# A change to a kernel

A Trainium2 kernel in Tile for eight cores. Each change is traced through the code before it is run; then its result is given, and at the end why.

## The inputs

From the reference program:

~~~python
D_MODEL = 1024
BATCH = 1
SEQ = 1024
DEPTH = 1
CHUNK = 64
N_META = 16
Q_BLOCK = 128
EPS = 1e-6
NEG_INF = -1e30
ROPE_BASE = 10000.0
FOX_HEADS = 8
FOX_HEAD_DIM = D_MODEL // (2 * FOX_HEADS)
FOX_WIDTH = FOX_HEADS * FOX_HEAD_DIM
MLA_HEADS = 8
MLA_NOPE_DIM = 64
MLA_ROPE_DIM = 32
MLA_V_DIM = D_MODEL // (2 * MLA_HEADS)
MLA_Q_RANK = D_MODEL // 4
MLA_KV_RANK = D_MODEL // 8
MLA_QK_DIM = MLA_NOPE_DIM + MLA_ROPE_DIM
MLA_WIDTH = MLA_HEADS * MLA_V_DIM
D_MIX = FOX_WIDTH + MLA_WIDTH
IN_SPLITS = (FOX_WIDTH, FOX_WIDTH, FOX_WIDTH, FOX_HEADS, FOX_WIDTH,
             MLA_Q_RANK, MLA_KV_RANK, MLA_ROPE_DIM, MLA_WIDTH)
D_IN = sum(IN_SPLITS)
kernel_name = "hybrid_fox_mla_parallel_heads"
_drawn_inputs = setup_float32
def setup_float32(seed: int = 0) -> dict:
    key = jax.random.key(0)
    ks = jax.random.split(key, 14)
    n = jax.random.normal
    f32 = jnp.float32
    return {
        "x": n(ks[0], (BATCH, SEQ, D_MODEL), f32),
        "meta": n(ks[1], (N_META, D_MODEL), f32),
        "norm_pre": 1.0 + 0.05 * n(ks[2], (DEPTH, D_MODEL), f32),
        "norm_post": 1.0 + 0.05 * n(ks[3], (DEPTH, D_MODEL), f32),
        "w_in": n(ks[4], (DEPTH, D_MODEL, D_IN), f32) * D_MODEL ** -0.5,
        "b_f": 2.0 + 0.5 * n(ks[5], (DEPTH, FOX_HEADS), f32),
        "q_norm": 1.0 + 0.05 * n(ks[6], (DEPTH, MLA_Q_RANK), f32),
        "w_uq": n(ks[7], (DEPTH, MLA_Q_RANK, MLA_HEADS * MLA_QK_DIM), f32) * MLA_Q_RANK ** -0.5,
        "kv_norm": 1.0 + 0.05 * n(ks[8], (DEPTH, MLA_KV_RANK), f32),
        "w_ukv": n(ks[9], (DEPTH, MLA_KV_RANK, MLA_HEADS * (MLA_NOPE_DIM + MLA_V_DIM)), f32) * MLA_KV_RANK ** -0.5,
        "w_out": n(ks[10], (DEPTH, D_MIX, D_MODEL), f32) * D_MIX ** -0.5,
    }
def setup_float32(seed=0):
    import zlib
    import numpy as np
    out = dict(_drawn_inputs(seed))
    spreads = {}
    factors = {'q_norm': 5.054, 'kv_norm': 3.14}
    for name, (base, spread) in spreads.items():
        noise = np.random.default_rng([zlib.crc32(name.encode()), seed]).standard_normal(out[name].shape)
        drawn = base * np.exp(spread * noise) if base else spread * noise
        out[name] = __import__('jax').numpy.asarray(drawn.astype(out[name].dtype))
    for name, factor in factors.items():
        out[name] = (out[name] * factor).astype(out[name].dtype)
    return out
def setup_inputs():
    return {k: jnp.asarray(v).astype(jnp.bfloat16) for k, v in setup_float32(0).items()}
~~~

## The kernel

This version passes the check below.

~~~python
import numpy as np
import ml_dtypes
from concourse import mybir
import concourse.bass as bass
from concourse.masks import make_identity
from concourse.libnrt import PhysicalAddress
from concourse import replica_groups as rgs
BF = mybir.dt.bfloat16
F32 = mybir.dt.float32
A = mybir.AluOpType
AF = mybir.ActivationFunctionType
X = mybir.AxisListType.X
PSUM = bass.MemoryType.PSUM
NEG = -1e30
EPS = 1e-6
def input_shard_spec():
    return {}
def _consts():
    p = np.arange(128)
    bf = ml_dtypes.bfloat16
    triS = np.where(p[None, :] > p[:, None], NEG, 0.0)
    triT = triS.T
    mlaS = np.where((p[None, :] >= 64) & (p[:, None] < 64), NEG, 0.0)
    mlaT = mlaS.T
    upper = (p[:, None] <= p[None, :])
    group = ((p[:, None] % 32) == (p[None, :] % 32))
    metacol = (p < 16)[:, None]
    cb = np.concatenate([triS, triT, mlaS, mlaT, upper, group, metacol], axis=1).astype(bf)
    pos = np.concatenate([np.arange(1024) + 16, np.minimum(p, 15)]).astype(np.float32)
    inv = np.float32(10000.0) ** (-np.arange(0, 32, 2, dtype=np.float32) / np.float32(32))
    ang = pos[:, None] * inv[None, :].astype(np.float32)
    rope = np.concatenate([np.cos(ang), np.sin(ang)], axis=1).astype(np.float32)
    return cb, rope
def kernel(tc, ins, outs):
    nc = tc.nc
    cb_np, rope_np = _consts()
    ALL = [list(range(8))]
    x = ins["x"][0]
    w_in = ins["w_in"][0].rearrange("(k p) c -> p k c", p=128)
    nc.scalar.preload_act_table_set("natural_log_exp_and_others")
    with tc.tile_pool(name="sb", bufs=1) as pool, \
            tc.tile_pool(name="rot", bufs=3) as rot, \
            tc.tile_pool(name="pp", bufs=1, space=PSUM) as pp, \
            tc.manual_schedule():
        def bank(tag, bufs, dt=F32, n=512):
            return pp.tile([128, n], dt, name=tag, tag=tag, bufs=bufs)
        def col(ap, n):
            return ap.rearrange("p (k o) -> p k o", o=1).broadcast_to([128, ap.shape[1], n])
        junkw = pool.tile([128, 512], BF, name="junkw")
        nc.vector.memset(junkw[:].bitcast(F32), 0.0)
        xT = pool.tile([128, 8, 1024], BF, name="xT")
        xTm = pool.tile([128, 8, 128], BF, name="xTm")
        g8 = pool.tile([8, 128], BF, name="g8")
        nc.sync.dma_start(out=g8[:], in_=ins["norm_pre"][0].rearrange("(k p) -> k p", p=128))
        def load_x(t0, t1):
            nc.sync.dma_start_transpose(out=xT[:, :, 128 * t0:128 * t1], in_=x[128 * t0:128 * t1, :])
        load_x(0, 1)
        ident_t = pool.tile([128, 128], BF, name="ident")
        make_identity(nc, ident_t[:])
        ident = ident_t[:]
        apid = nc.scalar.partition_id()
        dpid = nc.vector.partition_id()
        gpid = nc.gpsimd.partition_id()
        wqk_raw = pool.tile([128, 8, 128], BF, name="wqk_raw")
        wn_raw = pool.tile([128, 8, 193], BF, name="wn_raw")
        def load_w(eng, i, dst, off, n=64):
            eng.dma_start(out=dst, in_=w_in[:, :, bass.ds(i * n + off, n)])
        load_w(nc.scalar, apid, wqk_raw[:, :, 0:64], 0)
        load_w(nc.scalar, apid, wqk_raw[:, :, 64:128], 512)
        load_w(nc.scalar, apid, wn_raw[:, :, 0:64], 1024)
        load_x(1, 2)
        pid = nc.sync.partition_id()
        load_w(nc.gpsimd, gpid, wn_raw[:, :, 64:65], 1536, 1)
        load_x(2, 3)
        load_x(3, 4)
        nc.vector.memset(xTm[:].bitcast(F32), 0.0)
        nc.sync.dma_start_transpose(out=xTm[:, :, 0:16], in_=ins["meta"][:, :])
        load_x(4, 6)
        load_x(6, 8)
        wlat = pool.tile([128, 8, 416], BF, name="wlat")
        nc.sync.dma_start(out=wlat[:], in_=w_in[:, :, 2056:2472])
        cb_d = nc.inline_tensor(cb_np)
        cb = pool.tile([128, 769], BF, name="cb")
        nc.sync.dma_start(out=cb[:], in_=cb_d[:, :])
        triS, triT, mlaS, mlaT = (cb[:, 128 * n:128 * n + 128] for n in range(4))
        bfb = pool.tile([128, 1], BF, name="bfb")
        nc.sync.dma_start(out=bfb[:], in_=ins["b_f"][0:1, bass.ds(pid, 1)].partition_broadcast(128))
        norms = pool.tile([128, 3], BF, name="norms")
        nc.sync.dma_start(out=norms[:, 0:2], in_=ins["q_norm"][0].rearrange("(k p) -> p k", p=128))
        nc.sync.dma_start(out=norms[:, 2:3], in_=ins["kv_norm"][0].rearrange("(k p) -> p k", p=128))
        rope_d = nc.inline_tensor(rope_np)
        rope_own = pool.tile([128, 32], F32, name="rope_own")
        nc.sync.dma_start(out=rope_own[:], in_=rope_d[bass.ds(pid * 128, 128), :])
        rope_meta = pool.tile([128, 32], F32, name="rope_meta")
        nc.sync.dma_start(out=rope_meta[:], in_=rope_d[1024:1152, :])
        wuq = pool.tile([128, 2, 768], BF, name="wuq")
        nc.sync.dma_start(out=wuq[:], in_=ins["w_uq"][0].rearrange("(k p) c -> p k c", p=128))
        wukv = pool.tile([128, 1024], BF, name="wukv")
        nc.sync.dma_start(out=wukv[:], in_=ins["w_ukv"][0])
        load_w(nc.sync, pid, wn_raw[:, :, 65:129], 1544)
        load_w(nc.sync, pid, wn_raw[:, :, 129:193], 2472)
        wukv_own = pool.tile([128, 128], BF, name="wukv_own")
        nc.sync.dma_start(out=wukv_own[:], in_=ins["w_ukv"][0][:, bass.ds(pid * 128, 128)])
        wout = pool.tile([128, 8, 1024], BF, name="wout")
        gpost = pool.tile([128, 256], BF, name="gpost")
        xres = pool.tile([128, 4, 256], BF, name="xres")
        def late_loads():
            for n in range(2):
                nc.sync.dma_start(out=wout[64 * n:64 * n + 64, :, :],
                                  in_=ins["w_out"][0][512 * n:512 * n + 512, :].rearrange("(r p) c -> p r c", p=64))
            xv = x.rearrange("(q t) d -> t q d", q=4)
            for g in range(4):
                nc.sync.dma_start(out=gpost[32 * g:32 * g + 32, :],
                                  in_=ins["norm_post"][0, 256 * g:256 * g + 256].partition_broadcast(32))
                nc.sync.dma_start(out=xres[32 * g:32 * g + 32, :, :],
                                  in_=xv[bass.ds(pid * 32, 32), :, 256 * g:256 * g + 256])
        eps = pool.tile([128, 1], F32, name="eps")
        nc.vector.memset(eps[:], EPS)
        onec = pool.tile([128, 1], BF, name="onec")
        nc.vector.memset(onec[:], 1.0)
        one32 = pool.tile([128, 1], F32, name="one32")
        nc.vector.memset(one32[:], 1.0)
        ones9 = pool.tile([128, 9], F32, name="ones9")
        nc.vector.memset(ones9[:], 1.0)
        gps0 = pp.tile([128, 8], BF, name="gps0", tag="C", bufs=1)
        nc.tensor.transpose(gps0[:], g8[:], ident_t[0:8, 0:8])
        gpre = pool.tile([128, 8], BF, name="gpre")
        nc.vector.tensor_copy(gpre[:], gps0[:])
        metaG = pool.tile([128, 8, 128], BF, name="metaG")
        pay = pool.tile([128, 8, 322], BF, name="pay")
        qT = pool.tile([128, 1024], BF, name="qT")
        kT = pool.tile([128, 1152], BF, name="kT")
        nc.gpsimd.memset(qT[64:128, :].bitcast(F32), 0.0)
        nc.gpsimd.memset(kT[64:128, :].bitcast(F32), 0.0)
        nc.gpsimd.memset(qT[64:67, :], 1.0)
        nc.gpsimd.memset(kT[96:97, 0:1040], 1.0)
        V = pool.tile([128, 9, 65], BF, name="V")
        nc.gpsimd.memset(V[:, 0:8, 64:65], 1.0)
        ones32 = pool.tile([128, 128], F32, name="ones32")
        nc.gpsimd.memset(ones32[:], 1.0)
        ones32 = ones32[:]
        mcol = {}
        for h in ("fox", "mla"):
            mcol[h] = pool.tile([128, 8, 3], F32, name=f"mcol_{h}")
            nc.gpsimd.memset(mcol[h][:], -3e38)
        kn = pool.tile([128, 8, 97], BF, name="kn")
        nc.gpsimd.memset(kn[:, :, 96:97], 1.0)
        nc.gpsimd.tensor_tensor(metaG[:], xTm[:], col(gpre[:], 128), A.mult)
        nc.gpsimd.memset(pay[:].bitcast(F32), 0.0)
        nc.gpsimd.memset(pay[:, :, 320:321], 1.0)
        ygs_t = [pool.tile([128, 8, 256], BF, name=f"yg{p}") for p in range(4)]
        for yg in ygs_t:
            nc.gpsimd.memset(yg[:].bitcast(F32), 0.0)
        upper_t = pool.tile([128, 257], F32, name="upper_t")
        upper, group, mcolmask = upper_t[:, 0:128], upper_t[:, 128:256], upper_t[:, 256:257]
        knm = pool.tile([128, 97], BF, name="knm")
        Vm = pool.tile([128, 65], BF, name="Vm")
        kTm = pool.tile([128, 128], BF, name="kTm")
        nc.gpsimd.memset(kTm[:].bitcast(F32), 0.0)
        norm32 = pool.tile([128, 3], F32, name="norm32")
        bf32 = pool.tile([128, 1], F32, name="bf32")
        negm = pool.tile([128, 9], F32, name="negm")
        nc.gpsimd.memset(negm[:, 1:9], -1.0)
        def late_setup():
            nc.gpsimd.tensor_copy(upper_t[:], cb[:, 512:769])
            for dst in (V[:, 8, 64:65], knm[:, 96:97], Vm[:, 64:65]):
                nc.gpsimd.tensor_copy(dst, mcolmask)
            nc.gpsimd.tensor_copy(norm32[:], norms[:])
            nc.gpsimd.tensor_copy(bf32[:], bfb[:])
            nc.gpsimd.tensor_scalar(negm[:, 0:1], mcolmask, -1.0, None, A.mult)
        wn = pool.tile([128, 8, 193], BF, name="wn")
        wqk = pool.tile([128, 8, 128], BF, name="wqk")
        nc.vector.scalar_tensor_tensor(wqk[:, :, 0:64], wqk_raw[:, :, 0:64], 0.125, col(gpre[:], 64), A.mult, A.mult)
        nc.vector.tensor_tensor(wqk[:, :, 64:128], wqk_raw[:, :, 64:128], col(gpre[:], 64), A.mult)
        def fold_wn(c0, c1):
            nc.vector.tensor_tensor(wn[:, :, c0:c1], wn_raw[:, :, c0:c1], col(gpre[:], c1 - c0), A.mult)
        def warm(n, w=512):
            ps = bank("B", 2)
            for _ in range(n):
                nc.tensor.matmul(ps[:, 0:w], lhsT=junkw[:, 0:128], rhs=junkw[:, 0:w], start=True, stop=True)
        r = pool.tile([128, 9], F32, name="r")
        rh = pool.tile([128, 9], BF, name="rh")
        rl = pool.tile([128, 9], BF, name="rl")
        z = pool.tile([128, 9], F32, name="z")
        rbs = pool.tile([128, 1152], F32, name="rbs")
        ssall = bank("O", 2)
        def blk(t):
            return xTm[:] if t == 8 else xT[:, :, 128 * t:128 * t + 128]
        def rstd(dst, src, n):
            nc.scalar.activation(dst, src, AF.Ln, bias=eps[:], scale=1.0 / n)
            nc.scalar.activation(dst, dst, AF.Exp, scale=-0.5)
        sqs, qkb, natb = {}, {}, {}
        def square(t, dve=False):
            sqs[t] = rot.tile([128, 8, 128], BF, name="sq", tag="sq", bufs=6)
            if dve:
                nc.vector.tensor_tensor(sqs[t][:], blk(t), blk(t), A.mult)
            else:
                nc.scalar.activation(sqs[t][:], blk(t), AF.Square)
        def qk_mm(t):
            if t % 2 == 0:
                qkb[t] = bank("A", 3)
            ps, src = qkb[t - t % 2], blk(t)
            for k in range(8):
                nc.tensor.matmul(ps[:, 128 * (t % 2):128 * (t % 2) + 128], lhsT=wqk[:, k, :], rhs=src[:, k, :],
                                 start=(k == 0), stop=(k == 7))
        def ss_mm(t):
            for k in range(8):
                nc.tensor.matmul(ssall[:, t:t + 1], lhsT=sqs[t][:, k, :], rhs=onec[:], start=(k == 0), stop=(k == 7))
        def r_of(t0, n):
            rr = r[:, t0:t0 + n]
            rstd(rr, ssall[:, t0:t0 + n], 1024)
            nc.vector.tensor_copy(rh[:, t0:t0 + n], rr)
            nc.vector.tensor_tensor(rl[:, t0:t0 + n], rr, rh[:, t0:t0 + n], A.subtract)
        nv = {}
        def natv(t):
            half, u = (1, t - 4) if t >= 4 else (0, t)
            if half not in nv:
                nv[half] = bank("B", 2)
            src = blk(t)
            for k in range(8):
                nc.tensor.matmul(nv[half][:, 65 * u:65 * u + 65], lhsT=src[:, k, :], rhs=wn[:, k, 0:65],
                                 start=(k == 0), stop=(k == 7))
        gb = {}
        def natg(t):
            if t % 4 == 0:
                gb[t // 4] = bank("A", 3)
            src, o = blk(t), 128 * (t % 4)
            for k in range(8):
                nc.tensor.matmul(gb[t // 4][:, o:o + 128], lhsT=src[:, k, :], rhs=wn[:, k, 65:193],
                                 start=(k == 0), stop=(k == 7))
        def evac_g(h):
            nc.vector.tensor_tensor(gates[h][:], gb[h][:].rearrange("p (b c) -> p b c", b=4),
                                    col(r[:, 4 * h:4 * h + 4], 128), A.mult)
        def rb_mm(t0, n):
            rb = bank("C", 1)
            for u in range(n):
                j = t0 + u
                o = rb[:, 128 * u:128 * u + 128]
                nc.tensor.matmul(o, lhsT=rh[:, j:j + 1].to_broadcast([128, 128]), rhs=ident, start=True, stop=False)
                nc.tensor.matmul(o, lhsT=rl[:, j:j + 1].to_broadcast([128, 128]), rhs=ident, start=False, stop=True)
            nc.scalar.copy(rbs[:, 128 * t0:128 * (t0 + n)], rb[:, 0:128 * n])
        def evac_z(half):
            t0, n = (4, 5) if half else (0, 4)
            src = nv[half][:, 0:65 * n].rearrange("p (b c) -> p b c", b=n)
            nc.vector.tensor_tensor(z[:, 1 + t0:5 + t0], src[:, 0:4, 64], r[:, t0:t0 + 4], A.mult)
            if half:
                nc.vector.tensor_tensor(z[:, 0:1], src[:, 4, 64:65], r[:, 8:9], A.mult)
        def evac_v(half):
            t0, n = (4, 5) if half else (0, 4)
            src = nv[half][:, 0:65 * n].rearrange("p (b c) -> p b c", b=n)
            nc.vector.tensor_tensor(V[:, t0:t0 + n, 0:64], src[:, :, 0:64], col(r[:, t0:t0 + n], 64), A.mult)
        def evac_qk(t0, n):
            c0, w = 128 * t0, 128 * n
            if t0 < 8:
                nc.vector.tensor_tensor(qT[0:64, c0:c0 + w], qkb[t0][0:64, 0:w], rbs[0:64, c0:c0 + w], A.mult)
            nc.vector.tensor_tensor(kT[0:64, c0:c0 + w], qkb[t0][64:128, 0:w], rbs[64:128, c0:c0 + w], A.mult)
        gates = [pool.tile([128, 4, 128], F32, name=f"gates{h}") for h in range(2)]
        gE = [pool.tile([128, 4, 128], F32, name=f"gE{h}") for h in range(2)]
        gs = [pool.tile([128, 4, 128], BF, name=f"gs{h}") for h in range(2)]
        def silu_a(h):
            nc.gpsimd.tensor_scalar(gE[h][:], gates[h][:], -1.0, 80.0, A.mult, A.min)
        def silu_b(h):
            nc.scalar.activation(gE[h][:], gE[h][:], AF.Exp)
            nc.gpsimd.tensor_scalar(gE[h][:], gE[h][:], 1.0, None, A.add)
        def silu_c(h):
            nc.vector.reciprocal(gE[h][:], gE[h][:])
            nc.gpsimd.tensor_tensor(gs[h][:], gates[h][:], gE[h][:], A.mult)
        nz = pool.tile([128, 9], F32, name="nz")
        lf = pool.tile([128, 9], F32, name="lf")
        pre = pool.tile([128, 9], F32, name="pre")
        ncum = pool.tile([128, 9], F32, name="ncum")
        n3 = pool.tile([128, 9, 3], BF, name="n3")
        def logf():
            nc.vector.tensor_scalar(z[:], z[:], bf32[:, 0:1], None, A.add)
            nc.vector.scalar_tensor_tensor(nz[:], z[:], -1.0, z[:], A.mult, A.min)
            nc.scalar.activation(nz[:], nz[:], AF.Exp)
            nc.scalar.activation(nz[:], nz[:], AF.Ln, bias=one32[:])
            nc.vector.scalar_tensor_tensor(lf[:], z[:], 0.0, nz[:], A.min, A.subtract)
            nc.vector.tensor_tensor(lf[:, 0:1], lf[:, 0:1], mcolmask, A.mult)
            nc.vector.memset(pre[:, 0:1], 0.0)
            nc.vector.tensor_tensor_scan(pre[:, 1:9], ones9[:, 0:8], lf[:, 0:8], 0.0, A.mult, A.add)
        def cum_mm():
          cps = bank("C", 1)
          nc.tensor.matmul(cps[:, 0:9], lhsT=upper, rhs=lf[:], start=True, stop=False)
          nc.tensor.matmul(cps[:, 0:9], lhsT=ones32, rhs=pre[:], start=False, stop=True)
          return cps
        def cum_parts(cps):
          nc.vector.tensor_tensor(n3[:, :, 0], cps[:, 0:9], negm[:], A.mult)
          nc.vector.tensor_tensor(ncum[:], cps[:, 0:9], negm[:], A.mult)
          nc.vector.tensor_tensor(n3[:, :, 1], ncum[:], n3[:, :, 0], A.subtract)
          nc.vector.tensor_tensor(ncum[:], ncum[:], n3[:, :, 0], A.subtract)
          nc.vector.tensor_tensor(n3[:, :, 2], ncum[:], n3[:, :, 1], A.subtract)
        def cum_rows(c):
            tiles = range(4 * c, min(9, 4 * c + 4))
            cr = bank("B", 2) if c < 2 else bank("C", 1)
            for u, j in enumerate(tiles):
                src = 0 if j == 8 else j + 1
                nc.tensor.matmul(cr[0:3, 128 * u:128 * u + 128], lhsT=n3[:, src, :], rhs=ident, start=True, stop=True)
            nn = 128 * len(tiles)
            if c == 1:
                nc.vector.tensor_copy(kT[64:67, 512 * c:512 * c + nn], cr[0:3, 0:nn])
            else:
                nc.scalar.copy(kT[64:67, 512 * c:512 * c + nn], cr[0:3, 0:nn])
        ownG = pool.tile([128, 8, 128], BF, name="ownG")
        rown = pool.tile([128, 1], F32, name="rown")
        qn = pool.tile([128, 8, 96], BF, name="qn")
        rp = pool.tile([128, 8, 64], F32, name="rp")
        e = pool.tile([128, 8, 322], BF, name="e")
        ems_t = [pool.tile([128, 8, 32], BF, name=f"em{p}") for p in range(4)]
        chan = {}
        yos = []
        def send(dst, src, **kw):
            cc, sems = chan["cc"], chan["sems"]
            sem = sems.pop(0)
            inc = cc.remote_dma_broadcast_einops(dst, src, remote_sem=sem, **kw)
            cc.wait_inc(sem, inc, acquire=[dst])
        def rope(dst, src, tab, nh, scl, eng=None):
            eng = eng or nc.vector
            c = tab[:, 0:16].rearrange("p (o f) -> p o f", o=1).broadcast_to([128, nh, 16])
            s = tab[:, 16:32].rearrange("p (o f) -> p o f", o=1).broadcast_to([128, nh, 16])
            tmp = rot.tile([128, nh, 64], F32, name="rp", tag=f"rp{nh}", bufs=2)
            for o, (xs, t) in enumerate((((0, 16), c), ((16, 32), s), ((0, 16), s), ((16, 32), c))):
                if scl is None:
                    eng.tensor_tensor(tmp[:, :, 16 * o:16 * o + 16], src[:, :, xs[0]:xs[1]], t, A.mult)
                else:
                    eng.scalar_tensor_tensor(tmp[:, :, 16 * o:16 * o + 16], src[:, :, xs[0]:xs[1]], scl, t, A.mult, A.mult)
            eng.tensor_tensor(dst[:, :, 0:16], tmp[:, :, 0:16], tmp[:, :, 16:32], A.subtract)
            eng.tensor_tensor(dst[:, :, 16:32], tmp[:, :, 32:48], tmp[:, :, 48:64], A.add)
        latb = {}
        ro, rm = rown[:], r[:, 8:9]
        cl = pool.tile([128, 416], BF, name="cl")
        clm = pool.tile([128, 160], BF, name="clm")
        junk = pool.tile([128, 256], F32, name="junk")
        s2 = pool.tile([128, 3], F32, name="s2")
        rs2 = pool.tile([128, 3], F32, name="rs2")
        cT = pool.tile([128, 512], BF, name="cT")
        kr1 = pool.tile([128, 1, 32], BF, name="kr1")
        qr = pool.tile([128, 8, 32], F32, name="qr")
        def lat_mm():
            nc.vector.tensor_copy(rown[:], r[:, bass.ds(dpid, 1)])
            lat = bank("A", 3)
            for k in range(8):
                nc.tensor.matmul(lat[:, 0:416], lhsT=ownG[:, k, :], rhs=wlat[:, k, :], start=(k == 0), stop=(k == 7))
            return lat
        def lat_evac(lat):
            nc.vector.tensor_scalar(cl[:], lat[:, 0:416], ro, None, A.mult)
            nc.scalar.activation(junk[:], cl[:, 0:256], AF.Square, accum_out=s2[:, 0:1])
            nc.scalar.activation(junk[:, 0:128], cl[:, 256:384], AF.Square, accum_out=s2[:, 1:2])
            rstd(rs2[:, 0:1], s2[:, 0:1], 256)
            rstd(rs2[:, 1:2], s2[:, 1:2], 128)
            rope(kr1[:], cl[:, 384:416].rearrange("p (o f) -> p o f", o=1), rope_own[:], 1, None, nc.gpsimd)
            nc.gpsimd.tensor_copy(kn[:, :, 64:96], kr1[:].broadcast_to([128, 8, 32]))
        def lat_tp():
            tp = bank("O", 2, BF, 1024)
            for n in range(3):
                nc.tensor.transpose(tp[:, 128 * n:128 * n + 128], cl[:, 128 * n:128 * n + 128], ident)
            for n in range(3):
                nc.vector.tensor_scalar(cT[:, 128 * n:128 * n + 128], tp[:, 128 * n:128 * n + 128], norm32[:, n:n + 1], None, A.mult)
        def latm_mm():
            latm = bank("A", 3)
            for k in range(8):
                nc.tensor.matmul(latm[:, 0:160], lhsT=metaG[:, k, :], rhs=wlat[:, k, 256:416], start=(k == 0), stop=(k == 7))
            nc.vector.tensor_scalar(clm[:], latm[:, 0:160], rm, None, A.mult)
            nc.scalar.activation(junk[:, 0:128], clm[:, 0:128], AF.Square, accum_out=s2[:, 2:3])
            rstd(rs2[:, 2:3], s2[:, 2:3], 128)
            rope(knm[:, 64:96].rearrange("p (o f) -> p o f", o=1), clm[:, 128:160].rearrange("p (o f) -> p o f", o=1),
                 rope_meta[:], 1, None, nc.gpsimd)
        def latm_tp():
            tp = bank("A", 3, BF, 1024)
            nc.tensor.transpose(tp[:, 0:128], clm[:, 0:128], ident)
            nc.vector.tensor_scalar(cT[:, 384:512], tp[:, 0:128], norm32[:, 2:3], None, A.mult)
        def mla_q(n):
            qp = bank("A", 3)
            for k in range(2):
                nc.tensor.matmul(qp[:, 0:384], lhsT=cT[:, 128 * k:128 * k + 128], rhs=wuq[:, k, 384 * n:384 * n + 384],
                                 start=(k == 0), stop=(k == 1))
            v = qp[:, 0:384].rearrange("p (h c) -> p h c", h=4)
            nc.scalar.activation(qr[:, 4 * n:4 * n + 4, :], v[:, :, 64:96], AF.Copy, scale=rs2[:, 0:1])
            nc.scalar.activation(qn[:, 4 * n:4 * n + 4, 0:64], v[:, :, 0:64], AF.Copy, scale=rs2[:, 0:1])
            if n == 1:
                rope(qn[:, :, 64:96], qr[:], rope_own[:], 8, None)
        def mla_kv(n):
            kvp = bank("A", 3)
            nc.tensor.matmul(kvp[:], lhsT=cT[:, 256:384], rhs=wukv[:, 512 * n:512 * n + 512], start=True, stop=True)
            v = kvp[:].rearrange("p (h c) -> p h c", h=4)
            if n == 0:
                nc.scalar.activation(kn[:, 0:4, 0:64], v[:, :, 0:64], AF.Copy, scale=rs2[:, 1:2])
                nc.scalar.activation(pay[:, 0:4, 256:320], v[:, :, 64:128], AF.Copy, scale=rs2[:, 1:2])
            else:
                nc.vector.tensor_scalar(kn[:, 4:8, 0:64], v[:, :, 0:64], rs2[:, 1:2], None, A.mult)
                nc.vector.tensor_scalar(pay[:, 4:8, 256:320], v[:, :, 64:128], rs2[:, 1:2], None, A.mult)
        def mla_kvm():
            kvm = bank("A", 3)
            nc.tensor.matmul(kvm[:, 0:128], lhsT=cT[:, 384:512], rhs=wukv_own[:], start=True, stop=True)
            nc.scalar.activation(knm[:, 0:64], kvm[:, 0:64], AF.Copy, scale=rs2[:, 2:3])
            nc.scalar.activation(Vm[:, 0:64], kvm[:, 64:128], AF.Copy, scale=rs2[:, 2:3])
        def mla_tk():
            tk = bank("B", 2, BF, 1024)
            for hh in range(8):
                nc.tensor.transpose(tk[0:97, 128 * hh:128 * hh + 128], kn[:, hh, :], ident)
            nc.scalar.copy(pay[0:97, :, 128:256], tk[0:97, :].rearrange("p (h c) -> p h c", h=8))
        def mla_tm():
            tm = bank("A", 3, BF, 1024)
            nc.tensor.transpose(tm[0:97, 0:128], knm[:], ident)
            nc.scalar.copy(kTm[0:97, :], tm[0:97, 0:128])
        def mla_tq():
            tq = bank("B", 2, BF, 1024)
            for hh in range(8):
                nc.tensor.transpose(tq[0:96, 128 * hh:128 * hh + 128], qn[:, hh, :], ident)
            nc.vector.tensor_copy(pay[0:96, :, 0:128], tq[0:96, :].rearrange("p (h c) -> p h c", h=8))
        def mla_send():
            send(e[:], pay[:], rearrange="R P S F -> S P R F")
        def q_of(h, i, rows):
            return qT[0:rows, 128 * i:128 * i + 128] if h == "fox" else e[0:rows, i, 0:128]
        def k_of(h, j, rows):
            if h == "fox":
                return kT[0:rows, 128 * j:128 * j + 128]
            return kTm[0:rows, :] if j == 8 else e[0:rows, j, 128:256]
        def v_of(h, j):
            if h == "fox":
                return V[:, j, :]
            return Vm[:] if j == 8 else e[:, j, 256:321]
        def kspan(h, j0, j1, rows):
            if h == "fox":
                return kT[0:rows, 128 * j0:128 * j1].rearrange("p (j c) -> p j c", c=128)
            return e[0:rows, j0:j1, 128:256]
        def max_meta(h):
            ps = bank("B", 2)
            for i in range(8):
                nc.tensor.matmul(ps[:, 16 * i:16 * i + 16], lhsT=q_of(h, i, 128), rhs=k_of(h, 8, 128)[:, 0:16],
                                 start=True, stop=True)
            nc.vector.tensor_reduce(mcol[h][:, :, 2], ps[:, 0:128].rearrange("p (i c) -> p i c", i=8), axis=X, op=A.max)
        def max_block(h, i):
            for c in range(i // 4 + 1):
                j0, j1 = 4 * c, min(i + 1, 4 * c + 4)
                n = 128 * (j1 - j0)
                ps = bank("B", 2)
                last = j1 == i + 1
                nc.tensor.matmul(ps[:, 0:n], lhsT=q_of(h, i, 128), rhs=kspan(h, j0, j1, 128), start=True, stop=not last)
                if last:
                    nc.tensor.matmul(ps[:, n - 128:n], lhsT=ident, rhs=triS if h == "fox" else mlaS, start=False, stop=True)
                nc.vector.tensor_reduce(mcol[h][:, i, c:c + 1], ps[:, 0:n], axis=X, op=A.max)
            if i % 2:
                mb = rot.tile([128, 2], BF, name="mb", tag="mb")
                nc.vector.tensor_reduce(mb[:], mcol[h][:, i - 1:i + 1, :], axis=X, op=A.max, negate=True)
                mbs[h, i // 2] = mb
        mbs = {}
        def max_rows(h, p):
            mb = mbs[h, p]
            ps = bank("C", 1)
            for u in range(2):
                nc.tensor.matmul(ps[:, 128 * u:128 * u + 128], lhsT=mb[:, u:u + 1].to_broadcast([128, 128]), rhs=ident,
                                 start=True, stop=True)
            if h == "fox":
                nc.scalar.copy(qT[96:97, 256 * p:256 * p + 256], ps[96:97, 0:256])
            else:
                nc.scalar.copy(e[96:97, 2 * p:2 * p + 2, 0:128], ps[96:97, 0:256].rearrange("p (j c) -> p j c", c=128))
        mix = pool.tile([128, 8, 128], BF, name="mix")
        mixu = pool.tile([128, 8, 64], F32, name="mixu")
        Obank = {}
        def gate_fox(h):
            nc.gpsimd.tensor_tensor(mix[:, 4 * h:4 * h + 4, 0:64], mixu[:, 4 * h:4 * h + 4, :], gs[h][:, :, 0:64], A.mult)
        finished = set()
        pend = []
        def finish_block(h, i):
            O = Obank.pop((h, i))
            finished.add((h, i))
            rc = rot.tile([128, 1], F32, name="rc", tag="rc")
            nc.vector.reciprocal(rc[:], O[:, 64:65])
            if h == "fox":
                nc.vector.tensor_scalar(mixu[:, i, :], O[:, 0:64], rc[:, 0:1], None, A.mult)
                return
            o0 = 64
            nc.vector.scalar_tensor_tensor(mix[:, i, o0:o0 + 64], O[:, 0:64], rc[:, 0:1], gs[i // 4][:, i % 4, o0:o0 + 64], A.mult, A.mult)
        def flush():
            P, grp = pend.pop(0)
            for u, (h, i, j) in enumerate(grp):
                if j == 8:
                    Obank[h, i] = bank("O", 2)[:, 0:65]
                nc.tensor.matmul(Obank[h, i], lhsT=P[:, 128 * u:128 * u + 128], rhs=v_of(h, j),
                                 start=(j == 8), stop=(j == i))
                if j == i:
                    finish_block(h, i)
        def soft_group(grp):
            ps = bank("A", 3)
            for u, (h, i, j) in enumerate(grp):
                o = ps[:, 128 * u:128 * u + 128]
                diag = j == i
                nc.tensor.matmul(o, lhsT=k_of(h, j, 128), rhs=q_of(h, i, 128), start=True, stop=not diag)
                if diag:
                    nc.tensor.matmul(o, lhsT=ident, rhs=triT if h == "fox" else mlaT, start=False, stop=True)
            P = rot.tile([128, 512], BF, name="P", tag="P", bufs=4)
            n = 128 * len(grp)
            nc.scalar.activation(P[:, 0:n], ps[:, 0:n], AF.Exp, scale=1.0 if grp[0][0] == "fox" else 96.0 ** -0.5)
            pend.append((P, grp))
            if len(pend) > 2:
                flush()
        def groups(h, i0, i1):
            tiles = [(h, i, j) for i in range(i0, i1) for j in [8] + list(range(i + 1))]
            return [tiles[n:n + 4] for n in range(0, len(tiles), 4)]
        yw = outs[0][0]
        def piece(p):
            tp2 = bank("B", 2, BF, 1024)
            for u in range(2):
                nc.tensor.transpose(tp2[:, 128 * u:128 * u + 128], mix[:, 2 * p + u, :], ident)
            mt = rot.tile([128, 8, 32], BF, name="mt", tag="mt", bufs=4)
            nc.vector.tensor_copy(mt[:].rearrange("p s f -> p (s f)"), tp2[:, 0:256])
            em = ems_t[p]
            send(em[:], mt[:], rearrange="R P S F -> S P R F")
            return em
        ypb = {}
        def to_root(p, yg, yo):
            cc, sem = chan["cc"], chan["sems"].pop(0)
            yos.append(yo)
            for arm in tc.SwitchCoreId([mybir.EngineType.Pool], n=256):
                rank = arm.logical % 8
                node = arm.node_id_4
                phys = [rgs.logical_to_physical_core_id(arm.logical - rank + k, node) for k in range(8)]
                root = PhysicalAddress.from_phys(phys[0], node_id=node)
                masks = [rgs.get_dma_mask_from_physical(one, phys[0]) for one in phys]
                incs = [bin(m).count("1") for m in masks]
                cc.remote_dma(yg[:, rank, :], yo[:], remote_sem=sem, local_sem=chan["sent"], pid=root.pnc,
                              routing_id=root.rid, dma_engine_mask=masks[rank])
                if rank == 0:
                    cc.wait_inc(sem, sum(incs), acquire=[yg[:]])
                if len(yos) == 4:
                    cc.wait_inc(chan["sent"], 4 * incs[rank], acquire_for_writing=[one[:] for one in yos],
                                block_collective=True)
        def outproj_a(p):
            em = ems[p]
            yp = bank("A", 3)
            for rr_ in range(8):
                for g in range(4):
                    nc.tensor.matmul(yp[32 * g:32 * g + 32, 0:256], lhsT=em[:, rr_, :], rhs=wout[:, rr_, 256 * g:256 * g + 256],
                                     start=(rr_ == 0), stop=(rr_ == 7), tile_position=(0, 32 * g))
            js = rot.tile([128, 256], F32, name="js", tag="js", bufs=2)
            s1 = rot.tile([128, 1], F32, name="s1", tag="s1", bufs=2)
            nc.scalar.activation(js[:], yp[:, 0:256], AF.Square, scale=1.0 / 32, accum_out=s1[:])
            ypb[p] = yp, s1
        def outproj_b(p):
            yp, s1 = ypb.pop(p)
            gps = bank("C", 1)
            nc.tensor.matmul(gps[:, 0:1], lhsT=group, rhs=s1[:], start=True, stop=True)
            t1 = rot.tile([128, 256], F32, name="t1", tag="t1", bufs=2)
            nc.vector.tensor_tensor(t1[:], yp[:, 0:256], gpost[:], A.mult)
            r1 = rot.tile([128, 1], F32, name="r1", tag="r1", bufs=2)
            rstd(r1[:], gps[:, 0:1], 1)
            yo = rot.tile([128, 256], BF, name="yo", tag="yo", bufs=4)
            nc.vector.scalar_tensor_tensor(yo[:], t1[:], r1[:, 0:1], xres[:, p, :], A.mult, A.add)
            yg = ygs_t[p]
            to_root(p, yg, yo)
            for g in range(4):
                dst = yw[256 * p:256 * p + 256, 256 * g:256 * g + 256].rearrange("(r t) f -> t r f", r=8)
                nc.sync.dma_start(out=dst, in_=yg[32 * g:32 * g + 32, :, :])
        warm(8)
        square(0)
        qk_mm(0)
        warm(1)
        square(1)
        qk_mm(1)
        fold_wn(0, 65)
        ss_mm(0)
        ss_mm(1)
        natv(0)
        natv(1)
        square(2)
        r_of(0, 2)
        qk_mm(2)
        natv(2)
        square(3)
        qk_mm(3)
        natv(3)
        rb_mm(0, 2)
        square(8, True)
        evac_qk(0, 2)
        ss_mm(2)
        ss_mm(3)
        ss_mm(8)
        r_of(2, 2)
        r_of(8, 1)
        qk_mm(8)
        natv(8)
        square(4)
        square(5, True)
        rb_mm(2, 2)
        evac_qk(2, 2)
        rb_mm(8, 1)
        evac_qk(8, 1)
        evac_z(0)
        evac_v(0)
        qk_mm(4)
        natv(4)
        qk_mm(5)
        natv(5)
        ss_mm(4)
        ss_mm(5)
        square(6)
        square(7, True)
        r_of(4, 2)
        rb_mm(4, 2)
        evac_qk(4, 2)
        qk_mm(6)
        natv(6)
        qk_mm(7)
        natv(7)
        nc.vector.tensor_tensor(ownG[:], xT[:, :, bass.ds(dpid * 128, 128)], col(gpre[:], 128), A.mult)
        ss_mm(6)
        ss_mm(7)
        r_of(6, 2)
        late_setup()
        evac_z(1)
        logf()
        lat = lat_mm()
        cps = cum_mm()
        lat_evac(lat)
        lat_tp()
        cum_parts(cps)
        rb_mm(6, 2)
        evac_qk(6, 2)
        evac_v(1)
        mla_q(0)
        mla_q(1)
        mla_kv(0)
        mla_kv(1)
        outs_all = [e[:]] + [t[:] for t in ems_t] + [t[:] for t in ygs_t]
        with tc.collective(replica_groups=ALL, shared_outs=outs_all, sems=10) as cc:
            chan["cc"], chan["sems"], chan["sent"] = cc, list(cc.sems[:9]), cc.sems[9]
            cum_rows(2)
            cum_rows(0)
            max_meta("fox")
            mla_tk()
            mla_tq()
            mla_send()
            late_loads()
            max_block("fox", 0)
            max_block("fox", 1)
            fold_wn(65, 193)
            cum_rows(1)
            max_rows("fox", 0)
            max_block("fox", 2)
            for t in range(4):
                natg(t)
            evac_g(0)
            silu_a(0)
            max_block("fox", 3)
            silu_b(0)
            def gates_two():
                for t in range(4, 8):
                    natg(t)
                evac_g(1)
                silu_a(1)
            extra = [latm_mm, lambda: silu_c(0), gates_two, latm_tp, mla_kvm, lambda: silu_b(1), mla_tm, lambda: silu_c(1)]
            ems = {}
            outd, opened = [], {}
            clock = [0]
            when = {}
            def advance():
                clock[0] += 1
                for q in range(4):
                    if ("mla", 2 * q + 1) in finished and q not in fin:
                        fin[q] = clock[0]
                q = len(ems)
                if q in fin and clock[0] > fin[q]:
                    ems[q] = piece(q)
                    when[q] = clock[0]
                for q in range(4):
                    if q in ems and q not in opened and clock[0] - when[q] >= 4:
                        outproj_a(q)
                        opened[q] = clock[0]
                    elif q in opened and q not in outd and clock[0] - opened[q] >= 2:
                        outproj_b(q)
                        outd.append(q)
            fin = {}
            todo, gated = [], 0
            for step in range(8):
                h, p = ("fox", "mla")[step // 4], step % 4
                todo += [(h, i, j) for i in (2 * p, 2 * p + 1) for j in [8] + list(range(i + 1))]
                grps = []
                while len(todo) >= 4:
                    grps.append(todo[:4])
                    todo = todo[4:]
                blocks = []
                if step + 2 < 8:
                    h2, p2 = ("fox", "mla")[(step + 2) // 4], (step + 2) % 4
                    blocks = [(h2, 2 * p2), (h2, 2 * p2 + 1)]
                if step == 2:
                    max_meta("mla")
                rows = [("R", (("fox", "mla")[(step + 1) // 4], (step + 1) % 4))] if step + 1 < 8 else []
                seq = [("G", g) for g in grps[:1]] + [("M", m) for m in blocks[:1]] + [("G", g) for g in grps[1:2]] + rows
                seq += [("G", g) for g in grps[2:3]] + [("M", m) for m in blocks[1:]] + [("G", g) for g in grps[3:]]
                for kind, arg in seq:
                    if kind == "G":
                        soft_group(arg)
                    elif kind == "M":
                        max_block(*arg)
                    else:
                        max_rows(*arg)
                    if extra:
                        extra.pop(0)()
                    if ("fox", 3) in finished and gated == 0 or ("fox", 7) in finished and gated == 1:
                        gate_fox(gated)
                        gated += 1
                    advance()
            while pend:
                flush()
            while len(ems) < 4:
                ems[len(ems)] = piece(len(ems))
            for q in range(4):
                if q not in opened:
                    outproj_a(q)
                if q not in outd:
                    outproj_b(q)
~~~

## The check

Each version is built for the chip and then run in the instruction-level simulator with its race detector on. The run must end, and the outputs must be finite and agree with the reference within bounds. A version can fail by a data race, a semaphore race, a deadlock, NaN or inf, wrong values, a read of memory that it has not written, or a refusal by the build. The simulator fills memory that was never written with NaN and refuses most reads of bytes that still belong to an earlier tile. Tile gives a tile its slot at its first write; tiles of one tag take their slots in the order in which the code first writes them, while other ready work may be reordered; a deadlock over slots is found when the kernel is built. The race detector takes semaphore waits and drains, with what follows from them, as order. Queue order serves between TensorE's matmuls and transposes, except in the row-tile case below; on another engine it does not order a compute instruction's write after an earlier compute instruction's read, whatever the distance. It also counts as data races, when nothing orders them, two engines on one PSUM bank and 32-partition quadrant, reads included; two matmuls from different row tiles of one tiling mode into one bank and quadrant; and two Pool instructions in which different Q7 cores both read or both write the same 16 partitions, the cores being counted from each operand's start partition. A wait on an engine's compute instruction covers its earlier compute instructions. Most reads of SBUF or PSUM bytes last written under another tensor's name are refused, padding included.

## Change 1, to the kernel above

~~~diff
--- before.py
+++ after.py
@@ -93,12 +93,12 @@
         nc.sync.dma_start(out=rope_own[:], in_=rope_d[bass.ds(pid * 128, 128), :])
         rope_meta = pool.tile([128, 32], F32, name="rope_meta")
         nc.sync.dma_start(out=rope_meta[:], in_=rope_d[1024:1152, :])
+        load_w(nc.sync, pid, wn_raw[:, :, 65:129], 1544)
+        load_w(nc.sync, pid, wn_raw[:, :, 129:193], 2472)
         wuq = pool.tile([128, 2, 768], BF, name="wuq")
         nc.sync.dma_start(out=wuq[:], in_=ins["w_uq"][0].rearrange("(k p) c -> p k c", p=128))
         wukv = pool.tile([128, 1024], BF, name="wukv")
         nc.sync.dma_start(out=wukv[:], in_=ins["w_ukv"][0])
-        load_w(nc.sync, pid, wn_raw[:, :, 65:129], 1544)
-        load_w(nc.sync, pid, wn_raw[:, :, 129:193], 2472)
         wukv_own = pool.tile([128, 128], BF, name="wukv_own")
         nc.sync.dma_start(out=wukv_own[:], in_=ins["w_ukv"][0][:, bass.ds(pid * 128, 128)])
         wout = pool.tile([128, 8, 1024], BF, name="wout")
@@ -172,8 +172,8 @@
         wqk = pool.tile([128, 8, 128], BF, name="wqk")
         nc.vector.scalar_tensor_tensor(wqk[:, :, 0:64], wqk_raw[:, :, 0:64], 0.125, col(gpre[:], 64), A.mult, A.mult)
         nc.vector.tensor_tensor(wqk[:, :, 64:128], wqk_raw[:, :, 64:128], col(gpre[:], 64), A.mult)
-        def fold_wn(c0, c1):
-            nc.vector.tensor_tensor(wn[:, :, c0:c1], wn_raw[:, :, c0:c1], col(gpre[:], c1 - c0), A.mult)
+        def fold_wn(c0, c1, eng=None):
+            (eng or nc.vector).tensor_tensor(wn[:, :, c0:c1], wn_raw[:, :, c0:c1], col(gpre[:], c1 - c0), A.mult)
         def warm(n, w=512):
             ps = bank("B", 2)
             for _ in range(n):
@@ -223,7 +223,7 @@
         gb = {}
         def natg(t):
             if t % 4 == 0:
-                gb[t // 4] = bank("A", 3)
+                gb[t // 4] = bank("O", 2)
             src, o = blk(t), 128 * (t % 4)
             for k in range(8):
                 nc.tensor.matmul(gb[t // 4][:, o:o + 128], lhsT=src[:, k, :], rhs=wn[:, k, 65:193],
@@ -261,9 +261,8 @@
             nc.gpsimd.tensor_scalar(gE[h][:], gates[h][:], -1.0, 80.0, A.mult, A.min)
         def silu_b(h):
             nc.scalar.activation(gE[h][:], gE[h][:], AF.Exp)
-            nc.gpsimd.tensor_scalar(gE[h][:], gE[h][:], 1.0, None, A.add)
-        def silu_c(h):
-            nc.vector.reciprocal(gE[h][:], gE[h][:])
+            nc.scalar.activation(gE[h][:], gE[h][:], AF.Ln, bias=one32[:])
+            nc.scalar.activation(gE[h][:], gE[h][:], AF.Exp, scale=-1.0)
             nc.gpsimd.tensor_tensor(gs[h][:], gates[h][:], gE[h][:], A.mult)
         nz = pool.tile([128, 9], F32, name="nz")
         lf = pool.tile([128, 9], F32, name="lf")
@@ -344,10 +343,9 @@
             return lat
         def lat_evac(lat):
             nc.vector.tensor_scalar(cl[:], lat[:, 0:416], ro, None, A.mult)
-            nc.scalar.activation(junk[:], cl[:, 0:256], AF.Square, accum_out=s2[:, 0:1])
-            nc.scalar.activation(junk[:, 0:128], cl[:, 256:384], AF.Square, accum_out=s2[:, 1:2])
-            rstd(rs2[:, 0:1], s2[:, 0:1], 256)
-            rstd(rs2[:, 1:2], s2[:, 1:2], 128)
+            nc.scalar.activation(junk[:], cl[:, 0:256], AF.Square, scale=256.0 ** -0.5, accum_out=s2[:, 0:1])
+            nc.scalar.activation(junk[:, 0:128], cl[:, 256:384], AF.Square, scale=128.0 ** -0.5, accum_out=s2[:, 1:2])
+            rstd(rs2[:, 0:2], s2[:, 0:2], 1)
             rope(kr1[:], cl[:, 384:416].rearrange("p (o f) -> p o f", o=1), rope_own[:], 1, None, nc.gpsimd)
             nc.gpsimd.tensor_copy(kn[:, :, 64:96], kr1[:].broadcast_to([128, 8, 32]))
         def lat_tp():
@@ -395,7 +393,7 @@
             nc.scalar.activation(knm[:, 0:64], kvm[:, 0:64], AF.Copy, scale=rs2[:, 2:3])
             nc.scalar.activation(Vm[:, 0:64], kvm[:, 64:128], AF.Copy, scale=rs2[:, 2:3])
         def mla_tk():
-            tk = bank("B", 2, BF, 1024)
+            tk = bank("A", 3, BF, 1024)
             for hh in range(8):
                 nc.tensor.transpose(tk[0:97, 128 * hh:128 * hh + 128], kn[:, hh, :], ident)
             nc.scalar.copy(pay[0:97, :, 128:256], tk[0:97, :].rearrange("p (h c) -> p h c", h=8))
@@ -404,7 +402,7 @@
             nc.tensor.transpose(tm[0:97, 0:128], knm[:], ident)
             nc.scalar.copy(kTm[0:97, :], tm[0:97, 0:128])
         def mla_tq():
-            tq = bank("B", 2, BF, 1024)
+            tq = bank("A", 3, BF, 1024)
             for hh in range(8):
                 nc.tensor.transpose(tq[0:96, 128 * hh:128 * hh + 128], qn[:, hh, :], ident)
             nc.vector.tensor_copy(pay[0:96, :, 0:128], tq[0:96, :].rearrange("p (h c) -> p h c", h=8))
@@ -603,53 +601,56 @@
         natv(6)
         qk_mm(7)
         natv(7)
-        nc.vector.tensor_tensor(ownG[:], xT[:, :, bass.ds(dpid * 128, 128)], col(gpre[:], 128), A.mult)
+        nc.gpsimd.tensor_tensor(ownG[:], xT[:, :, bass.ds(gpid * 128, 128)], col(gpre[:], 128), A.mult)
         ss_mm(6)
         ss_mm(7)
         r_of(6, 2)
         late_setup()
         evac_z(1)
         logf()
+        fold_wn(65, 193, nc.gpsimd)
         lat = lat_mm()
         cps = cum_mm()
+        rb_mm(6, 2)
         lat_evac(lat)
         lat_tp()
+        evac_qk(6, 2)
         cum_parts(cps)
-        rb_mm(6, 2)
-        evac_qk(6, 2)
-        evac_v(1)
+        natg(0)
+        natg(1)
         mla_q(0)
         mla_q(1)
+        natg(2)
+        natg(3)
         mla_kv(0)
         mla_kv(1)
+        evac_g(0)
+        silu_a(0)
         outs_all = [e[:]] + [t[:] for t in ems_t] + [t[:] for t in ygs_t]
         with tc.collective(replica_groups=ALL, shared_outs=outs_all, sems=10) as cc:
             chan["cc"], chan["sems"], chan["sent"] = cc, list(cc.sems[:9]), cc.sems[9]
-            cum_rows(2)
-            cum_rows(0)
-            max_meta("fox")
+            natg(4)
+            natg(5)
             mla_tk()
+            natg(6)
             mla_tq()
             mla_send()
             late_loads()
+            natg(7)
+            cum_rows(2)
+            cum_rows(0)
+            evac_v(1)
+            max_meta("fox")
             max_block("fox", 0)
             max_block("fox", 1)
-            fold_wn(65, 193)
-            cum_rows(1)
+            evac_g(1)
+            silu_b(0)
+            silu_a(1)
             max_rows("fox", 0)
             max_block("fox", 2)
-            for t in range(4):
-                natg(t)
-            evac_g(0)
-            silu_a(0)
+            cum_rows(1)
             max_block("fox", 3)
-            silu_b(0)
-            def gates_two():
-                for t in range(4, 8):
-                    natg(t)
-                evac_g(1)
-                silu_a(1)
-            extra = [latm_mm, lambda: silu_c(0), gates_two, latm_tp, mla_kvm, lambda: silu_b(1), mla_tm, lambda: silu_c(1)]
+            extra = [latm_mm, latm_tp, mla_kvm, lambda: silu_b(1), mla_tm]
             ems = {}
             outd, opened = [], {}
             clock = [0]
~~~

### Trace

1. The hunks, in order.
 - The two `wn_raw` gate loads move ahead of `wuq` and `wukv` on the sync queue.
 - `fold_wn` gains an engine argument.
 - `natg` takes its bank from tag O (2 slots) instead of A (3 slots).
 - `silu_b` becomes Exp, Ln(1+E), Exp(-L), then the Pool product. `silu_c` is gone.
 - `lat_evac` scales inside the Square and makes one `rstd` over `rs2[:, 0:2]`.
 - `mla_tk` and `mla_tq` go from B to A.
 - `ownG` is made on Pool with `gpid`.
 - `fold_wn(65, 193)` runs on Pool before `lat_mm`.
 - `rb_mm(6, 2)` moves between `cum_mm` and `lat_evac`, and `evac_qk(6, 2)` comes before `cum_parts`.
 - `natg`, `evac_g`, `silu_a`, `cum_rows`, `evac_v(1)` and the maxima are re-interleaved. `extra` shrinks to five entries.

2. Loads and fold. `wn_raw[:, :, 65:129]` and `[129:193]` still have their writers before the fold, and the columns do not overlap the other loads. The Pool fold reads SBUF `wn_raw` and `gpre` and writes SBUF `wn`. The Trainium skill bars GpSimd from PSUM, and these operands are in SBUF. `natg(0)` is the first reader of `wn[:, :, 65:193]` and comes after the fold in the code. Closed.

3. `ownG` on Pool. `gpid = nc.gpsimd.partition_id()` belongs to the engine that now uses it, and `gpid * 128` with width 128 stays within 1024 for ids 0 to 7. `dpid` is still used for `rown`. The operand starts at partition 0 over 128 partitions, so each Q7 core keeps its own 16. Closed.

4. Latent norms. Square with `scale=256.0 ** -0.5` sums to the mean of squares, and `rstd(..., 1)` then gives Ln(mean + eps) and Exp(-0.5·). For 128 columns the same holds. Both columns of `s2[:, 0:2]` are written by the two accumulators just before. Column 2 is written later, by `latm_mm`. Values are unchanged.

5. Gate. E = exp(min(-g, 80)), at most about 5.5e34, which is finite in fp32. In exact arithmetic Ln(1+E) is at most about 80, and exp(-80) is finite and positive. The result is 1/(1+E). `one32` is memset early. Is a reader left without `silu_c`? `gs[h]` is now written at the end of `silu_b`. `silu_b(0)` is in the prologue and `silu_b(1)` is the fourth extra. Step 0 has 5 tiles, hence one group, and the order G, M, R, M gives four pops, so `silu_b(1)` runs in step 0. `gate_fox(0)` and `gate_fox(1)` come later. `mla_tm` pops at the first item of step 1, before `max_meta("mla")` at step 2. Closed.

6. Tag O, two slots. The first writes run `ssall`, the `lat_tp` tile, `gb[0]`, `gb[1]`, then the `Obank` tiles. `gb[0]` needs `ssall` released; its last reader is the Ln of `r_of(6, 2)`, earlier in the code. `gb[1]` needs the `lat_tp` tile, read by three `tensor_scalar` lines earlier in the code. The first `Obank` follows `evac_g(0)`, the second `evac_g(1)`. Closed.

7. Tag A, three slots: `qkb[0]` a0, `qkb[2]` a1, `qkb[8]` a2, `qkb[4]` a0, `qkb[6]` a1, `lat` a2, `mla_q(0)` a0, `mla_q(1)` a2. The last takes the slot freed by the `tensor_scalar` of `lat_evac`, which stands earlier. The `mla_kv`, `mla_tk` and `mla_tq` tiles are each evacuated in the function that fills them. This order closes provided `evac_qk(6, 2)` can run.

8. Tag B, two slots: the warm tiles take b0 and b1, `nv[0]` b0, `nv[1]` b1 (from `natv(8)`). `cum_rows(0)` takes b0 after `evac_v(0)`. `evac_v(1)` now stands after `cum_rows(0)` and before `max_meta("fox")`, which takes b1. Every release precedes the write that needs it.

9. Tag C, one slot. Does the new order release it in time? `cps = bank("C", 1)` in `cum_mm` takes the only C slot, written by two matmuls. Its readers are `nc.vector.tensor_tensor(n3[:, :, 0], cps[:, 0:9], negm[:], A.mult)` and the `ncum` line, both in `cum_parts`. The next C tile is `rb = bank("C", 1)` in `rb_mm(6, 2)`. The old code ran `cum_parts(cps)` before `rb_mm(6, 2)`. The new code runs `cum_mm`, `rb_mm(6, 2)`, `lat_evac`, `lat_tp`, `evac_qk(6, 2)`, `cum_parts(cps)`. So the first matmul into `rb` needs a slot whose last readers are written later.

10. Following the cycle in code order. The `rb` matmul on TensorE waits for the `cps` readers on VectorE. In front of those on VectorE stand the `cT` lines of `lat_tp`, which need TensorE transposes issued behind the `rb` matmul. There also stands `evac_qk(6, 2)`, which reads `rbs[0:64, 768:1024]`, filled by `nc.scalar.copy(rbs[:, 128 * t0:128 * (t0 + n)], rb[:, 0:128 * n])`, itself fed by `rb`. VectorE's queue is strict FIFO by the PSUM page of the Trainium skill, and TensorE's matmuls start in program order. Each queue waits on the other.

11. Could the scheduler break the cycle? Only by moving `cum_parts` ahead of `evac_qk(6, 2)` on VectorE and `lat_tp`'s transposes ahead of `rb`. No data dependency forbids it: `cum_parts` reads `cps` and `negm` only, and writes `n3` and `ncum`. Reordering of ready work is allowed in general, but the body sits in `tc.manual_schedule()`, whose name indicates that the written order is kept. Its definition is not printed. The passing code nowhere needs such a reversal in the other tags checked, and steps 7 and 8 show it avoided. If code order holds, the cycle is certain.

12. Remaining moves. `cum_rows(1)` writes `kT[64:67, 512:1024]` after `max_block("fox", 2)`. Blocks 0 to 3 read columns below 512 plus the meta block from `cum_rows(2)`, and block 4 comes after it. `evac_v(1)` writes `V` blocks 4 to 8 before the first soft group flushes. `mla_send` still follows both `pay` evacuations. Nothing else opens.

13. Weighing. Values, operands and the tags A, B and O close. The one-slot C tag is inverted: `rb` needs the slot of `cps` while the readers of `cps` stand behind work that needs `rb`. The remaining doubt is whether the builder may hoist `cum_parts`. The forecast is a slot deadlock found when the kernel is built.

Verdict before the run: it deadlocks (chance of passing: 25 in 100).

### Result

The version deadlocked.

~~~text
concourse.bass_interp.DeadlockException: Deadlock detected!
Tile C_591 (needed by I-592, InstMatmult from kernel.py::239) is waiting for a slot of tag 'C' (without tag= or offset=, a tile's tag is its name) of pool 'pp' (bufs=1); all of that tag's slots are held by C_588.
If the tiles on a line above must be live at the same time, raise bufs= for their tag or give some of them another tag.
Core 0, ins I-593, InstMatmult from kernel.py::240 deadlocked waiting for instruction I-592, InstMatmult from kernel.py::239 to start in instruction I-593
Core 0, ins I-594, InstMatmult from kernel.py::239 deadlocked waiting for instruction I-593, InstMatmult from kernel.py::240 to start in instruction I-594
Core 0, ins I-595, InstMatmult from kernel.py::240 deadlocked waiting for instruction I-594, InstMatmult from kernel.py::239 to start in instruction I-595
Core 0, ins I-595, InstMatmult from kernel.py::240 deadlocked waiting for instruction I-593, InstMatmult from kernel.py::240 to start in instruction I-595
Core 0, ins I-596, InstTensorCopy from kernel.py::241 deadlocked waiting for instruction I-593, InstMatmult from kernel.py::240 to complete in instruction I-596
Core 0, ins I-596, InstTensorCopy from kernel.py::241 deadlocked waiting for instruction I-595, InstMatmult from kernel.py::240 to complete in instruction I-596
Core 0, ins I-598, InstActivation from kernel.py::346 deadlocked waiting for instruction I-596, InstTensorCopy from kernel.py::241 to start in instruction I-598
Core 0, ins I-599, InstActivation from kernel.py::347 deadlocked waiting for instruction I-598, InstActivation from kernel.py::346 to complete in instruction I-599
Core 0, ins I-600, InstActivation from kernel.py::190 deadlocked waiting for instruction I-599, InstActivation from kernel.py::347 to complete in instruction I-600
Core 0, ins I-600, InstActivation from kernel.py::190 deadlocked waiting for instruction I-598, InstActivation from /op
~~~

## Trying a fix

Steps 9 and 10 found this: C_588 is `cps`, C_591 is `rb`, and I-592 is its first matmul; I-596 is the copy to `rbs`. The one C slot must pass to `rb` before `cum_mm` takes it, which keeps both early.

~~~diff
--- before.py
+++ after.py
@@ -611,6 +611,6 @@
         fold_wn(65, 193, nc.gpsimd)
         lat = lat_mm()
+        rb_mm(6, 2)
         cps = cum_mm()
-        rb_mm(6, 2)
         lat_evac(lat)
         lat_tp()
~~~

`rb` now follows the tile of `rb_mm(4, 2)` and is freed by its own scalar copy, which needs nothing written later. `cps` follows and is freed by `cum_parts`, before `cum_rows(2)` takes C. `evac_qk(6, 2)` can run. The counts of banks stay the same. A second fault in the moved gate work on Pool or tag O could still show, but the walk over tags A, B and O finds none. Chance of passing: 88 in 100.

The patched version passed the check.

The run confirms that the order closes in the simulator with the other hunks left in; no run tested them alone, and the patched version was not run on a chip. The patch cures the fault, but the `cps` matmuls now wait for the copy out of `rb`. "The one C slot must pass to `rb`" is too strong: `cum_parts(cps)` placed before `rb_mm(6, 2)` would also free it in time.

## Why change 1 failed

The rule that decides is the check's: tiles of one tag are first written in code order, and here `bufs=1` lets the second start only after the last reader of the first. In the passing kernel `cum_parts(cps)` stood before `rb_mm(6, 2)`, so the slot was free in time.

The build stops while the instructions are being ordered, so no program exists and nothing reaches a chip.

The trace in hindsight. Steps 9 and 10 decided it, and both hold: the message shows the waiting matmul, the stuck copy and the stalled activations of `lat_evac` behind it.

Step 11 left open whether the builder may hoist `cum_parts`, resting on the name `tc.manual_schedule()`, whose definition is not printed. The result settles that the builder did not do so here. The pass of the patched version, which swaps two calls and leaves the rest of the change in place, agrees with the closing of tags A, B and O and of the gate arithmetic.

One word of step 11 is too strong: "Only". Hoisting `cum_parts` on VectorE ahead of both the `cT` lines of `lat_tp` and `evac_qk(6, 2)` would also break the cycle, with the transposes of `lat_tp` left behind `rb`. The verdict does not rest on that word.

To carry over. When calls are reordered around a PSUM tag with one slot, list that tag's tiles in the new code order and check that each tile's last reader stands before the next tile's first write. Where it does not, check that nothing that reader waits for waits in turn for that first write.
